# A change to a kernel

A Trainium2 kernel in Tile for eight cores. Each change is traced through the code before it is run; then its result is given, and at the end why.

## The inputs

From the reference program:

~~~python
D_MODEL = 1024
BATCH = 1
SEQ = 512
DEPTH = 2
ATT_HEADS = 8
ATT_HEAD_DIM = 64
ATT_ROPE_DIM = ATT_HEAD_DIM // 4
ATT_ROPE_THETA = 500000.0
DILATED_GROUPS = ((128, 1), (512, 4), (2048, 16))
RET_HEADS = 8
RET_QK_DIM = 64
RET_V_DIM = 2 * RET_QK_DIM
RET_THETA = 10000.0
RET_CHUNK = 128
D_FF = 4 * D_MODEL
PLE_DIM = 256
NORM_EPS = 1e-6
GN_EPS = 1e-5
MASK_VALUE = -1e30
ATT_W = ATT_HEADS * ATT_HEAD_DIM
RET_QK_W = RET_HEADS * RET_QK_DIM
RET_V_W = RET_HEADS * RET_V_DIM
IN_SPLITS = (ATT_W, ATT_W, ATT_W, RET_QK_W, RET_QK_W, RET_V_W, RET_V_W, D_MODEL, D_MODEL)
IN_WIDTH = sum(IN_SPLITS)
kernel_name = "hybrid_dilated_attn_retention_block"
_drawn_inputs = setup_float32
def setup_float32(seed: int = 0) -> dict:
    key = jax.random.key(0)
    ks = jax.random.split(key, 16)
    def dense(k, shape, fan_in):
        return jax.random.normal(k, shape, jnp.float32) * (fan_in ** -0.5)
    def gain(k):
        return 1.0 + 0.05 * jax.random.normal(k, (DEPTH, D_MODEL), jnp.float32)
    expo = 5.0 + jnp.arange(RET_HEADS, dtype=jnp.float32)
    base_logit = jnp.log(jnp.exp2(expo) - 1.0)
    ret_decay_logit = base_logit[None, None, :] + 0.1 * jax.random.normal(ks[10], (DEPTH, 2, RET_HEADS), jnp.float32)
    return {
        "x": jax.random.normal(ks[0], (BATCH, SEQ, D_MODEL), jnp.float32),
        "p": jax.random.normal(ks[1], (DEPTH, BATCH, SEQ, PLE_DIM), jnp.float32),
        "w_in": dense(ks[2], (DEPTH, D_MODEL, IN_WIDTH), D_MODEL),
        "w_att_out": dense(ks[3], (DEPTH, ATT_W, D_MODEL), ATT_W),
        "w_ret_out": dense(ks[4], (DEPTH, RET_V_W, D_MODEL), RET_V_W),
        "w_out": dense(ks[5], (DEPTH, D_MODEL, D_MODEL), D_MODEL),
        "w_mlp_up": dense(ks[6], (DEPTH, D_MODEL, D_FF), D_MODEL),
        "w_mlp_down": dense(ks[7], (DEPTH, D_FF, D_MODEL), D_FF),
        "w_ple_gate": dense(ks[8], (DEPTH, D_MODEL, D_MODEL), D_MODEL),
        "w_ple_proj": dense(ks[9], (DEPTH, PLE_DIM, D_MODEL), PLE_DIM),
        "ret_decay_logit": ret_decay_logit,
        "norm_mix_pre": gain(ks[11]),
        "norm_mix_post": gain(ks[12]),
        "norm_mlp_pre": gain(ks[13]),
        "norm_mlp_post": gain(ks[14]),
        "norm_ple": gain(ks[15]),
    }
def setup_float32(seed=0):
    import zlib
    import numpy as np
    out = dict(_drawn_inputs(seed))
    spreads = {}
    factors = {}
    for name, (base, spread) in spreads.items():
        noise = np.random.default_rng([zlib.crc32(name.encode()), seed]).standard_normal(out[name].shape)
        drawn = base * np.exp(spread * noise) if base else spread * noise
        out[name] = __import__('jax').numpy.asarray(drawn.astype(out[name].dtype))
    for name, factor in factors.items():
        out[name] = (out[name] * factor).astype(out[name].dtype)
    return out
def setup_inputs():
    return {k: jnp.asarray(v).astype(jnp.bfloat16) for k, v in setup_float32(0).items()}
~~~

## The kernel

This version passes the check below. Parts that the changes do not touch are left out, as marked.

~~~python
import numpy as np
import ml_dtypes
from concourse import mybir
import concourse.bass as bass
AF = mybir.ActivationFunctionType
ALU = mybir.AluOpType
BF = mybir.dt.bfloat16
F32 = mybir.dt.float32
AX = ("core_a", "core_b", "hbm")
NEPS, GEPS = 1e-6, 1e-5
L, S, D = 2, 512, 1024
def input_shard_spec():
    return {
        "x": (None, AX, None),
        "p": (None, None, AX, None),
        "w_mlp_up": (None, None, AX),
        "w_mlp_down": (None, AX, None),
        "ret_decay_logit": (None, None, AX),
    }
def _tables():
    pos = np.arange(S).reshape(8, 2, 32).transpose(1, 0, 2).reshape(-1).astype(np.float64)
    cosA = np.ones((128, S))
# ... lines 23 to 53 left out
def kernel(tc, ins, outs):
    nc = tc.nc
    G = [list(range(8))]
    V, A, T, PO = nc.vector, nc.scalar, nc.tensor, nc.gpsimd
# ... lines 58 to 63 left out
    with ExitStack() as es:
        cp = es.enter_context(tc.sbuf_pool(name="consts", bufs=1))
        wp = es.enter_context(tc.sbuf_pool(name="w", bufs=1))
        ap = es.enter_context(tc.sbuf_pool(name="act", bufs=1))
        sp = es.enter_context(tc.sbuf_pool(name="small", bufs=2))
        pf = es.enter_context(tc.psum_pool(name="pf", bufs=5))
        pt = es.enter_context(tc.psum_pool(name="pt", bufs=2))
        pk = es.enter_context(tc.psum_pool(name="pk", bufs=1))
        ET = mybir.EngineType
        es.enter_context(tc.manual_schedule(engines={ET.PE, ET.Activation, ET.DVE, ET.SP}))
        def load(o, i, eng=None):
            (eng or nc.sync).dma_start(out=o, in_=i)
        GR = range(2)
        xb = [cp.tile([128, 256], BF, name=f"xb{g}") for g in GR]
        for g in GR:
            for q in range(4):
                load(xb[g][32 * q:32 * q + 32, :], ins["x"][0, 32 * g:32 * g + 32, 256 * q:256 * q + 256], (nc.sync, A)[g])
        cb = cp.tile([128, 2368], BF, name="cb")
        load(cb[:, 0:320], dbf[:, 0:320], A)
        pre = cp.tile([128, 2], F32, name="pre")
        V.memset(pre[:], 0.0)
        A.activation(out=pre[:], in_=pre[:], func=AF.Exp)
        lnm = cp.tile([128, 3, 384], F32, name="lnm")
        ident, perm = cb[:, 0:128], cb[:, 128:256]
        sel = cb[:, 256:320].rearrange("p (b m) -> p b m", b=2)
        cosq, sinq, cosk, sink = (cb[:, 320 + 512 * i:832 + 512 * i] for i in range(4))
        nhalf = cp.tile([128, 4], F32, name="nhalf")
        V.memset(nhalf[:], -0.5)
        itab = cp.tile([128, 128], F32, name="itab")
        PO.iota(itab[:], pattern=[[1, 128]], base=128, channel_multiplier=-1, allow_small_or_imprecise_dtypes=True)
        dl = cp.tile([128, 4], BF, name="dl")
        load(dl[:], ins["ret_decay_logit"].rearrange("a b c -> (a b c)").unsqueeze(0).to_broadcast([128, 4]), PO)
        load(cb[:, 320:2368], dbf[:, 320:2368], PO)
        dtab = cp.tile([128, 800], F32, name="dtab")
        for q in range(4):
            PO.iota(dtab[32 * q:32 * q + 32], pattern=[[1, 800]], base=-288 - 64 * q, channel_multiplier=-1, allow_small_or_imprecise_dtypes=True)
        wz = cp.tile([128, 384], BF, name="wz")
        V.memset(wz[:], 0.0)
        m4 = cp.tile([128, 128], F32, name="m4")
        V.tensor_scalar(out=m4[:], in0=itab[:], scalar1=128.0, scalar2=1.0 / D, op0=ALU.is_equal, op1=ALU.mult)
        mt = cp.tile([128, 128], F32, name="mt")
        for o in (32.0, 64.0, 96.0, 160.0, 192.0, 224.0):
            V.tensor_scalar(out=mt[:], in0=itab[:], scalar1=o, scalar2=1.0 / D, op0=ALU.is_equal, op1=ALU.mult)
            V.tensor_tensor(out=m4[:], in0=m4[:], in1=mt[:], op=ALU.add)
        gate_t = cp.tile([1, 32], BF, name="gate_t")
        misc = pk.tile([128, 512], F32, name="misc")
        cnt = {"gate": 0, "stat": 0}
        def gate(t):
            i = cnt["gate"]
            cnt["gate"] += 1
            load(gate_t[0:1, i:i + 1], t)
        def warm(n):
            for _ in range(n):
                T.matmul(misc[:, 128:512], lhsT=wz[:, 0:128], rhs=wz[:], start=True, stop=True)
        gains = {}
        def load_gain(l, nm):
            t = wp.tile([128, 256], BF, name=f"g_{nm}", tag=f"g_{nm}")
            for q in range(4):
                load(t[32 * q:32 * q + 32, :], ins[nm][l, 256 * q:256 * q + 256].unsqueeze(0).to_broadcast([32, 256]))
            gains[nm] = t
        W = {}
        WIN = ((0, 64, 0), (1536, 64, 64), (512, 64, 128), (2048, 64, 192), (1024, 64, 640), (2560, 128, 704),
               (3584, 128, 256), (4608, 256, 384))
        def win_tile():
            return wp.tile([128, 8, 832], BF, name="win", tag="win")
        def load_win(w, l, lo, hi):
            src = ins["w_in"][l]
            for base, wd, dst in WIN[lo:hi]:
                load(w[:, :, dst:dst + wd], src[:, bass.ds(pid * wd + base, wd)].rearrange("(k p) n -> p k n", p=128))
        def load_big(l, key, nm, kt, n, ch, order=None, new=True):
            if new:
                W[key] = wp.tile([128, kt, n], BF, name=key, tag={"wout": "wsq", "wgate": "wsq"}.get(key, key))
            w = W[key]
            src = ins[nm][l].rearrange("(k p) n -> p k n", p=128)
            for k in (order or range(0, kt, ch)):
                load(w[:, k:k + ch, :], src[:, k:k + ch, :])
        load_gain(0, "norm_mix_pre")
        win = win_tile()
        load_win(win, 0, 0, 4)
        def full():
            return pf.tile([128, 512], F32, name="mm", tag="mm")
        def half():
            return full()[:, 0:256]
        def means(s, n=1):
            i = cnt["stat"] % 32
            cnt["stat"] += 1
            ps = misc[:, 4 * i:4 * i + n]
            T.matmul(ps, lhsT=m4[:], rhs=s, start=True, stop=True)
            return ps
        def small(nm, n=1):
            return sp.tile([128, n], F32, name=nm, tag=nm, bufs=4)
        def sq_sum(src, acc=None, scale=1.0):
            junk = sp.tile([128, 256], BF, name="junk", tag="junk", bufs=2)
            if acc is None:
                acc = small("ss")[:]
            A.activation(out=junk[:], in_=src, func=AF.Square, scale=scale, accum_out=acc)
            return acc
        def powr(x, n=1):
            r = small("pw", 4)
            PO.tensor_tensor(out=r[:, 0:n], in0=x, in1=nhalf[:, 0:n], op=ALU.pow)
            return r
        def plus_eps(ps, n=1):
            x = small("rx", 2)
            V.tensor_scalar(out=x[:, 0:n], in0=ps, scalar1=NEPS, scalar2=None, op0=ALU.add)
            return x[:, 0:n]
        KO = (0, 2, 4, 6, 1, 3, 5, 7)
        JS = (slice(0, 128), slice(128, 256))
        def transpose_u(u, uT, j, eng):
            tp = pt.tile([128, 4, 32], BF, name="tp", tag="tp")
            T.transpose(tp[:].rearrange("p q r -> p (q r)"), u[:, JS[j]], ident)
            if eng is A:
                A.copy(out=uT[:, j], in_=tp[:])
            else:
                V.tensor_copy(out=uT[:, j], in_=tp[:])
        def utiles():
            return sp.tile([128, 256], BF, name="u", tag="u", bufs=4), sp.tile([128, 2, 4, 32], BF, name="uT", tag="uT", bufs=4)
        def views(uT):
            return [uT[:, j, q] for j in range(2) for q in range(4)]
        def gather2(srcs, dsts):
            with tc.collective(replica_groups=G, shared_outs=[d[:] for d in dsts], sems=len(dsts)) as cc:
                incs = []
                for s, t, d in zip(cc.sems, srcs, dsts):
                    incs.append(cc.remote_dma_broadcast_einops(d[:], t, remote_sem=s, repeat="R p f -> S p R f"))
                for s, d, i in zip(cc.sems, dsts, incs):
                    cc.wait_inc(s, i, acquire=[d[:]])
        def gather_u(uT, g):
            uas = [ap.tile([128, 8, 128], BF, name=f"ua{g}{j}", tag=f"ua{g}{j}", bufs=2) for j in range(2)]
            gather2([uT[:, j].rearrange("p q r -> p (q r)") for j in range(2)], uas)
            return [u[:, :, 32 * q:32 * q + 32] for u in uas for q in range(4)]
        def row_mm(ps, lts, w, kks, order):
            for kk in kks:
                for q in range(4):
                    T.matmul(ps[32 * q:32 * q + 32, 0:256], lhsT=lts[kk], rhs=w[:, order[kk], 256 * q:256 * q + 256],
                             start=kk == 0, stop=kk == 7, tile_position=(0, 32 * q))
        def scaled_u(h, r, gain):
            u, uT = utiles()
            for j in range(2):
                V.scalar_tensor_tensor(out=u[:, JS[j]], in0=h[:, JS[j]], scalar=r, in1=gain[:, JS[j]], op0=ALU.mult, op1=ALU.mult)
            return u, uT
        warm(9)
        ssx = sp.tile([128, 2], F32, name="ssx")
        for g in GR:
            sq_sum(xb[g][:], ssx[:, g:g + 1])
        lg = cp.tile([128, 4], F32, name="lg")
        t0 = cp.tile([128, 4], F32, name="lg0")
        t1 = cp.tile([128, 4], F32, name="lg1")
        V.tensor_copy(out=lg[:], in_=dl[:])
        V.tensor_scalar(out=t0[:], in0=lg[:], scalar1=0.0, scalar2=None, op0=ALU.min)
        V.scalar_tensor_tensor(out=t1[:], in0=t0[:], scalar=2.0, in1=lg[:], op0=ALU.mult, op1=ALU.subtract)
        A.activation(out=t1[:], in_=t1[:], func=AF.Exp)
        rx = powr(plus_eps(means(ssx[:], 2), 2), 2)
        warm(3)
        ua = []
        for g in GR:
            u, uT = scaled_u(xb[g], rx[:, g:g + 1], gains["norm_mix_pre"])
            transpose_u(u, uT, 0, A)
            transpose_u(u, uT, 1, (A, V)[g])
            ua.append(gather_u(uT, g))
        V.tensor_scalar(out=t1[:], in0=t1[:], scalar1=1.0, scalar2=None, op0=ALU.add)
        A.activation(out=t1[:], in_=t1[:], func=AF.Ln)
        gate(uT[0:1, 1, 3, 0:1])
        load_win(win, 0, 4, 6)
        load(lnm[:].rearrange("p g n -> p (g n)"), dff[:, :])
        load_win(win, 0, 6, 7)
        load_win(win, 0, 7, 8)
        h = []
        for g in GR:
            hx = ap.tile([128, 256], F32, name=f"h{g}", tag=f"h{g}", bufs=2)
            V.tensor_copy(out=hx[:], in_=xb[g][:])
            h.append(hx)
        V.tensor_tensor(out=lg[:], in0=t0[:], in1=t1[:], op=ALU.subtract)
        nlg = cp.tile([128, 4], F32, name="nlg")
        V.tensor_scalar(out=nlg[:], in0=lg[:], scalar1=-1.0, scalar2=None, op0=ALU.mult)
        def decay(l):
            e = cp.tile([128, 800], F32, name=f"E{l}", tag="E")
            V.tensor_scalar(out=e[:], in0=dtab[:], scalar1=nlg[:, 2 * l + 1:2 * l + 2], scalar2=None, op0=ALU.mult)
            V.scalar_tensor_tensor(out=e[:], in0=dtab[:], scalar=lg[:, 2 * l:2 * l + 1], in1=e[:], op0=ALU.mult, op1=ALU.min)
            A.activation(out=e[:], in_=e[:], func=AF.Exp)
            return e
        def dist(tab, b):
            o = 288 - 256 * (b % 2) - 32 * (b // 2)
            return tab[:, o:o + 512].rearrange("p (c g r) -> p g c r", g=2, r=32)
        def gcr(t):
            return t.rearrange("p (g c r) -> p g c r", g=2, r=32)
        E = [decay(0)]
        warm(5)
        COL = {"A": 0, "B": 128, "G": 256, "a": 384, "b": 512}
        def phase(win):
            return {
                "win": win, "ps": {},
                "x": [sp.tile([128, 512], BF, name="rp_x", tag="rp_x") for _ in range(2)],
                "qk": [ap.tile([128, 512], BF, name=nm, tag=nm) for nm in ("qT", "kT")],
                "va": ap.tile([128, 4, 2, 64], BF, name="va", tag="va"),
                "vr": ap.tile([128, 4, 128], BF, name="vr", tag="vr"),
                "sg": ap.tile([128, 512], F32, name="sg", tag="sg"),
                "sng": ap.tile([128, 8, 2, 64], BF, name="sng", tag="sng"),
            }
        def gs(g):
            return slice(256 * g, 256 * g + 256)
        def proj(P, nm, g, k0, k1):
            if k0 == 0:
                P["ps"][nm, g] = half()
            ps = P["ps"][nm, g]
            for kk in range(k0, k1):
                T.matmul(ps[:], lhsT=P["win"][:, KO[kk], COL[nm]:COL[nm] + 128], rhs=ua[g][kk], start=kk == 0, stop=kk == 7)
        def ab_evac(P, i, g):
            A.copy(out=P["x"][i][:, gs(g)], in_=P["ps"]["AB"[i], g][:])
        def rope_mm(P, i, g):
            P["ps"]["s", i, g] = sw = half()
            T.matmul(sw[:], lhsT=perm, rhs=P["x"][i][:, gs(g)], start=True, stop=True)
        def rope_dve(P, i, g):
            x, sw = P["x"][i], P["ps"]["s", i, g]
            cos, sin = ((cosq, sinq), (cosk, sink))[i]
            a = sp.tile([128, 256], BF, name="rp_a", tag="rp_a")
            V.tensor_tensor(out=a[:], in0=x[:, gs(g)], in1=cos[:, gs(g)], op=ALU.mult)
            b = sp.tile([128, 256], BF, name="rp_b", tag="rp_b")
            V.tensor_tensor(out=b[:], in0=sw[:], in1=sin[:, gs(g)], op=ALU.mult)
            V.tensor_tensor(out=P["qk"][i][:, gs(g)], in0=a[:], in1=b[:], op=ALU.add)
        def vproj(P, g, hb, k0=0, k1=8):
            if hb == 0 and k0 == 0:
                P["ps"]["v", g] = full()[:, 0:384].rearrange("p (b n) -> p b n", b=2)
            for kk in range(k0, k1):
                for o in range(4):
                    T.matmul(P["ps"]["v", g][32 * o:32 * o + 32, hb], lhsT=ua[g][kk][:, 4 * hb + o, :], rhs=P["win"][:, KO[kk], 640:832],
                             start=kk == 0, stop=kk == 7, tile_position=(0, 32 * o))
        def vevac(P, g):
            pv = P["ps"]["v", g]
            A.copy(out=P["vr"][:, 2 * g:2 * g + 2], in_=pv[:, :, 64:192])
            for dup in range(2):
                A.copy(out=P["va"][:, 2 * g:2 * g + 2, dup], in_=pv[:, :, 0:64])
        def g_act(P, g):
            P["ps"]["t", g] = tg = sp.tile([128, 256], F32, name="tgr", tag="tgr", bufs=3)
            A.activation(out=tg[:], in_=P["ps"]["G", g][:], func=AF.Tanh, scale=0.5)
        def g_dve(P, g):
            V.scalar_tensor_tensor(out=P["sg"][:, gs(g)], in0=P["ps"]["t", g][:], scalar=1.0, in1=P["ps"]["G", g][:], op0=ALU.add, op1=ALU.mult)
        def gab_act(P, i, g):
            A.activation(out=P["sng"][:, :, i, 32 * g:32 * g + 32], in_=P["ps"]["ab"[i], g][:].rearrange("p (s r) -> p s r", s=8), func=AF.Tanh, scale=0.5)
        P = phase(win)
        for g in GR:
            for k0, k1 in ((0, 4), (4, 8)):
                proj(P, "A", g, k0, k1)
                proj(P, "B", g, k0, k1)
            ab_evac(P, 0, g)
            ab_evac(P, 1, g)
            if g == 0:
                rope_mm(P, 0, 0)
                rope_mm(P, 1, 0)
                rope_dve(P, 0, 0)
                rope_dve(P, 1, 0)
        early = set()
        load_big(0, "watt", "w_att_out", 4, 1024, 1)
        load_big(0, "wret", "w_ret_out", 8, 1024, 1)
        load_gain(0, "norm_mix_post")
        load_gain(0, "norm_mlp_pre")
        word = (0, 2, 4, 6, 1, 3, 5, 7)
        for l in range(L):
            last = l + 1 == L
            if l:
                gate(ua_gate)
                load_big(l, "wret", "w_ret_out", 8, 1024, 1, order=range(4, 8), new=False)
                load_gain(l, "norm_mix_post")
                load_gain(l, "norm_mlp_pre")
            load_big(l, "wout", "w_out", 8, 1024, 1, order=word[:8 if l else 3])
            if l:
                for k0, k1 in ((0, 4), (4, 8)):
                    proj(P, "A", 1, k0, k1)
                    proj(P, "B", 1, k0, k1)
                ab_evac(P, 0, 1)
                ab_evac(P, 1, 1)
            else:
                vproj(P, 0, 0)
                vproj(P, 0, 1)
                vevac(P, 0)
            rope_mm(P, 0, 1)
            rope_dve(P, 0, 1)
            vproj(P, 1, 0)
            rope_mm(P, 1, 1)
            rope_dve(P, 1, 1)
            vproj(P, 1, 1)
            vevac(P, 1)
            qT, kT = P["qk"]
            va, vr, sg, sng = P["va"], P["vr"], P["sg"], P["sng"]
            sna = ap.tile([128, 8, 64], BF, name="sna", tag="sna")
            snr = ap.tile([128, 8, 64], BF, name="snr", tag="snr")
            AT = [None] * 4
# ... lines 349 to 351 left out
            def qk_mm(b):
                qps[b] = full()
                T.matmul(qps[b][:], lhsT=qT[0:64, b * 128:b * 128 + 128], rhs=kT[0:64, :], start=True, stop=True)
                rps[b] = full()
                T.matmul(rps[b][:], lhsT=kT[64:128, b * 128:b * 128 + 128], rhs=qT[64:128, :], start=True, stop=True)
            def mask_max(b):
                sm = sp.tile([128, 512], F32, name="sm", tag="sm")
                nmax = small("nmax")
                lo, g = 128 - 128 * (b % 2), 1 - b // 2
                V.tensor_tensor_reduce(out=sm[:].rearrange("p (g n) -> p g n", g=2), in0=qps[b][:].rearrange("p (g n) -> p g n", g=2),
                                       in1=lnm[:, g:g + 2, lo:lo + 256], scale=-1.0, scalar=3.0e38,
                                       op0=ALU.add, op1=ALU.min, accum_out=nmax[:])
                sms[b] = (sm, nmax)
            def expo(b):
                sm, nmax = sms[b]
                pe = sp.tile([128, 512], BF, name="pe", tag="pe")
                rs = small("rs")
                A.activation(out=pe[:], in_=sm[:], func=AF.Exp, scale=-1.0, bias=nmax[:], accum_out=rs[:])
                pes[b] = (pe, rs)
            def decay_mul(b):
                at = ap.tile([128, 512], BF, name="AT", tag="AT", bufs=4)
                V.tensor_tensor(out=gcr(at[:]), in0=gcr(rps[b][:]), in1=dist(E[l], b), op=ALU.mult)
                AT[b] = at
            def norm_diag(b):
                ri = small("ri")
                V.reciprocal(out=ri[:], in_=pes[b][1][:])
                d = sp.tile([128, 128], BF, name="dg", tag="dg")
                V.tensor_scalar(out=d[:], in0=ident, scalar1=ri[:, 0:1], scalar2=None, op0=ALU.mult)
                dg[b] = d
            tps, PTs = {}, {}
            def probs_t(b):
                tp = pt.tile([128, 4, 128], F32, name="tp", tag="tp")
                for kb in range(4):
                    T.matmul(tp[:, kb], lhsT=pes[b][0][:, kb * 128:kb * 128 + 128], rhs=dg[b][:], start=True, stop=True)
                tps[b] = tp
            def probs_c(b):
                PT = sp.tile([128, 4, 128], BF, name="PT", tag="PT")
                A.copy(out=PT[:], in_=tps[b][:])
                PTs[b] = PT
            def pv_mm(b):
                if b == 0:
                    st["ops"] = full()
                ops = st["ops"]
                for kb in range(4):
                    T.matmul(ops[:, b * 128:b * 128 + 128], lhsT=va[:, kb].rearrange("p a b -> p (a b)"), rhs=PTs[b][:, kb], start=kb == 0, stop=kb == 3)
            def fill(nm, g, k0, k1):
                if (nm, g) not in early:
                    proj(P, nm, g, k0, k1)
# ... lines 400 to 440 left out
            nb = sp.tile([128, 4], F32, name="nb", tag="nb")
            z = sp.tile([128, 4, 128], BF, name="z", tag="z", bufs=1)
# ... lines 443 to 457 left out
            for p in range(2):
                bst = sp.tile([128, 2, 6], F32, name="st", tag="st")
                mv = sp.tile([128, 2, 2], F32, name="mv", tag="mv")
# ... lines 461 to 464 left out
                gx = sp.tile([128, 2], F32, name="gx", tag="gx")
                V.tensor_scalar(out=gx[:], in0=mv[:, :, 1], scalar1=GEPS, scalar2=None, op0=ALU.add)
                gr = sp.tile([128, 2], BF, name="gr", tag="gr")
# ... lines 468 to 475 left out
            for p in range(2):
                dgr = sp.tile([128, 2, 128], BF, name="dgr", tag="dgr")
# ... lines 478 to 480 left out
            zt = pt.tile([128, 4, 128], F32, name="tp", tag="tp")
# ... lines 482 to 488 left out
            rca = ap.tile([128, 8, 64], BF, name="rca", tag="rca")
            rcr = ap.tile([128, 8, 64], BF, name="rcr", tag="rcr")
            rcg = ap.tile([128, 8, 2, 64], BF, name="rcg", tag="rcg")
            with tc.collective(replica_groups=G, shared_outs=[rca[:], rcr[:], rcg[:]], sems=3) as cc:
                def send(i, s_, d_):
                    return cc.remote_dma_broadcast_einops(d_, s_, remote_sem=cc.sems[i], rearrange="R p S f -> S p R f")
                i0 = send(0, sna[:], rca[:])
                cc.wait_inc(cc.sems[0], i0, acquire=[rca[:]])
                i1 = send(1, snr[:], rcr[:])
                cc.wait_inc(cc.sems[1], i1, acquire=[rcr[:]])
                i2 = send(2, sng[:].rearrange("p s a r -> p s (a r)"), rcg[:].rearrange("p s a r -> p s (a r)"))
                cc.wait_inc(cc.sems[2], i2, acquire=[rcg[:]])
            gate(snr[0:1, 0, 0:1])
            if not l:
                load_big(l, "wout", "w_out", 8, 1024, 1, order=word[3:], new=False)
            load_big(l, "wproj", "w_ple_proj", 2, 1024, 1)
            pb = wp.tile([64, 256], BF, name="pb", tag="pb")
# ... lines 506 to 510 left out
            ak = sp.tile([128, 4, 64], BF, name="ak", tag="ak")
# ... lines 512 to 529 left out
            g12 = sp.tile([128, 256], F32, name="g12", tag="g12", bufs=1)
            hg = [sp.tile([128, 256], F32, name=f"hg{g}", tag=f"hg{g}", bufs=1) for g in GR]
# ... lines 532 to 534 left out
            for i in range(2):
                gt = rcg[:, :, i, :]
                mA = sp.tile([128, 4, 64], F32, name="mA", tag="mA")
                mB = sp.tile([128, 4, 64], F32, name="mB", tag="hp")
                mT = sp.tile([128, 4, 64], BF, name=f"mT{i}", tag=f"mT{i}")
# ... lines 540 to 545 left out
            MO = (0, 2, 4, 6, 1, 3, 5, 7)
# ... lines 547 to 551 left out
            for g in GR:
                ss.append(sq_sum(ys[g][:, 0:256]))
                t = sp.tile([128, 256], F32, name="t2", tag="t2")
                V.tensor_tensor(out=t[:], in0=ys[g][:, 0:256], in1=g12[:], op=ALU.mult)
                t2_.append(t)
            for g in GR:
                warm(1)
                r.append(powr(plus_eps(means(ss[g]))))
                t = sp.tile([128, 256], F32, name="t1", tag="t1")
                V.tensor_tensor(out=t[:], in0=ys[g][:, 0:256], in1=g1[:], op=ALU.mult)
                t1_.append(t)
            warm(3)
            ua2 = []
            for g in GR:
                u, uT = utiles()
                for j in range(2):
                    V.scalar_tensor_tensor(out=u[:, JS[j]], in0=t2_[g][:, JS[j]], scalar=r[g][:, 0:1], in1=hg[g][:, JS[j]], op0=ALU.mult, op1=ALU.add)
                transpose_u(u, uT, 0, A)
                transpose_u(u, uT, 1, A)
                ua2.append(gather_u(uT, g))
            gate(uT[0:1, 1, 3, 0:1])
            load_big(l, "wdn", "w_mlp_down", 4, 1024, 1)
            load_big(l, "wgate", "w_ple_gate", 8, 1024, 1)
            hn = []
            q4s = sp.tile([128, 4], F32, name="q4s", tag="q4s")
            for g in GR:
                t = ap.tile([128, 256], F32, name=f"h{g}", tag=f"h{g}", bufs=2)
                V.scalar_tensor_tensor(out=t[:], in0=t1_[g][:], scalar=r[g][:, 0:1], in1=h[g][:], op0=ALU.mult, op1=ALU.add)
                hn.append(t)
                sq_sum(t[:], q4s[:, g:g + 1])
            h = hn
            tp = pt.tile([128, 2, 64], BF, name="tp", tag="tp")
            for j in range(2):
                T.transpose(tp[:, j], pb[:, j * 128:j * 128 + 128], ident[0:64, 0:64])
            pT = sp.tile([128, 2, 64], BF, name="pT", tag="pT")
# ... lines 587 to 596 left out
            hid = [ap.tile([128, 4, 256], BF, name=f"hid{g}", tag=f"hid{g}") for g in GR]
            part = [[ap.tile([128, 2, 512], BF, name=f"part{g}{hf}", tag=f"part{g}{hf}") for hf in range(2)] for g in GR]
            rsd = [[ap.tile([128, n, 512], BF, name=f"rsd{g}{i}", tag=f"rsd{g}{i}") for i, n in enumerate((2, 1, 1))] for g in GR]
            pss = {}
            def up(g, j, ft):
                if j == 0:
                    pss[g, ft] = half()
                for kk in range(4 * j, 4 * j + 4):
                    T.matmul(pss[g, ft][:], lhsT=W["wup"][:, KO[kk], ft * 128:ft * 128 + 128],
                             rhs=ua2[g][kk].rearrange("p s (b a) -> p b s a", b=2), start=kk == 0, stop=kk == 7)
            def relu2(g, ft):
                rl = sp.tile([128, 256], BF, name="rl", tag="rl", bufs=3)
                A.activation(out=rl[:], in_=pss[g, ft][:], func=AF.Relu)
                V.tensor_tensor(out=hid[g][:, ft], in0=rl[:], in1=rl[:], op=ALU.mult)
            def down(ps, g, hf, rb, fts, c=None):
                lo = 512 * hf + (256 * c if c else 0)
                n = 512 if c is None else 256
                for ft in fts:
                    T.matmul(ps[:, 0:n], lhsT=hid[g][:, ft, rb * 128:rb * 128 + 128], rhs=W["wdn"][:, ft, lo:lo + n], start=ft == 0, stop=ft == 3)
            def evac(eng, g, hf, rb, ps, c=None):
                o = part[g][hf][:, rb] if c is None else part[g][hf][:, rb, gs(c)]
                i = ps[:] if c is None else ps[:, 0:256]
                if eng is A:
                    A.copy(out=o, in_=i)
                else:
                    V.tensor_copy(out=o, in_=i)
            def rs_send(g, sel_):
                srcs = (part[g][0][:], part[g][1][:, 0:1], part[g][1][:, 1:2])
                with tc.collective(replica_groups=G, shared_outs=[rsd[g][i][:] for i in sel_], sems=len(sel_)) as cc:
                    incs = []
                    for s, i in zip(cc.sems, sel_):
                        incs.append(cc.remote_dma_broadcast_einops(rsd[g][i][:], srcs[i], remote_sem=s, rearrange="R (S a) b n -> S (R a) b n"))
                    for s, i, inc in zip(cc.sems, sel_, incs):
                        cc.wait_inc(s, inc, acquire=[rsd[g][i][:]])
            def rs_sum(g, hf):
                for rb in range(2):
                    src = rsd[g][0][:, rb] if hf == 0 else rsd[g][1 + rb][:, 0]
                    for c in range(2):
                        q = 2 * hf + c
                        T.matmul(ys[g][32 * q:32 * q + 32, 0:256], lhsT=sel[:, rb], rhs=src[:, gs(c)], start=rb == 0, stop=rb == 1, tile_position=(0, 32 * q))
            for ft in range(4):
                up(0, 0, ft)
            q4 = means(q4s[:], 4)
            x2 = sp.tile([128, 4], F32, name="x2", tag="x2")
            e2 = sp.tile([128, 2], F32, name="e2", tag="e2")
            x24 = sp.tile([128, 2], F32, name="x24", tag="x24")
# ... lines 643 to 646 left out
            x24 = sp.tile([128, 2], F32, name="x24", tag="x24")
            V.tensor_scalar(out=x24[:], in0=x2[:, 0:2], scalar1=4.0, scalar2=None, op0=ALU.mult)
            h16 = []
            for g in GR:
                t = sp.tile([128, 256], BF, name="u", tag="u", bufs=4)
# ... lines 652 to 654 left out
            for g in GR:
                t = ap.tile([128, 256], F32, name=f"pl{g}", tag=f"pl{g}")
# ... lines 657 to 661 left out
            for g in GR:
                t = sp.tile([128, 256], F32, name=f"hpl{g}", tag=f"hg{g}", bufs=1)
# ... lines 664 to 683 left out
                    evac(engs[3 + c], g, 1, 1, ps, c)
                    if c == 0 and mid[2]:
                        mid[2]()
            hT = []
            def hT_make(g):
                t = sp.tile([128, 2, 4, 32], BF, name=f"hT{g}", tag=f"hT{g}", bufs=1)
                transpose_u(h16[g], t, 0, A)
                transpose_u(h16[g], t, 1, A)
                hT.append(views(t))
            down_all(0)
            rs_send(0, (0, 1, 2))
            gate(part[0][1][0:1, 1, 0:1])
            if not last:
                win = win_tile()
                load_win(win, l + 1, 0, 6)
# ... lines 699 to 706 left out
            def gate_h(g):
                ps = full()
                row_mm(ps, hT[g], W["wgate"], range(8), KO)
                t = sp.tile([128, 256], F32, name="g1s", tag="t1")
                A.copy(out=t[:], in_=ps[:, 0:256])
                g1s[g] = t
            def ple_t(g):
                s3[g] = sp.tile([128, 4], F32, name="s3", tag="s3")
                tbs[g], tTs[g] = utiles()
                for j in range(2):
                    V.tensor_tensor(out=tbs[g][:, JS[j]], in0=ys[g][:, JS[j]], in1=gm[:, JS[j]], op=ALU.mult)
                sq_sum(ys[g][:, 0:256], s3[g][:, 0:1])
            def ple_tT(g):
                transpose_u(tbs[g], tTs[g], 0, A)
                transpose_u(tbs[g], tTs[g], 1, V)
                jk = sp.tile([128, 256], F32, name="jk", tag="t2")
                V.tensor_tensor_reduce(out=jk[:], in0=h[g][:], in1=tbs[g][:], scale=8.0, scalar=0.0, op0=ALU.mult, op1=ALU.add, accum_out=s3[g][:, 1:2])
                sq_sum(tbs[g][:], s3[g][:, 2:3], 2.0)
            def ple_stat(g):
                st4 = means(s3[g][:, 0:3], 3)
                s4 = sp.tile([128, 4], F32, name="s4", tag="s4")
# ... lines 728 to 733 left out
                hps[g] = sp.tile([128, 256], F32, name="hp", tag="hp")
# ... lines 735 to 739 left out
            def ple_g(g, kks):
                if kks[0] == 0:
                    gps[g] = half()
                row_mm(gps[g], views(tTs[g]), W["wgate"], kks, KO)
            def ple_fin(g):
                V.scalar_tensor_tensor(out=g1s[g][:], in0=gps[g][:], scalar=s_[g][:, 0:1], in1=g1s[g][:], op0=ALU.mult, op1=ALU.add)
                tg = sp.tile([128, 256], F32, name="tg", tag="tgr", bufs=3)
                A.activation(out=tg[:], in_=g1s[g][:], func=AF.Tanh, scale=rr[g][:, 0:1])
                V.tensor_tensor(out=tg[:], in0=tg[:], in1=pl[g][:], op=ALU.mult)
                if last:
                    t = ap.tile([128, 256], BF, name=f"hb{g}")
                    V.tensor_tensor(out=t[:], in0=tg[:], in1=hps[g][:], op=ALU.add)
                    hb[g] = t
                else:
                    t = ap.tile([128, 256], F32, name=f"h{g}", tag=f"h{g}", bufs=2)
                    V.tensor_tensor(out=t[:], in0=tg[:], in1=hps[g][:], op=ALU.add)
                    h[g] = t
                    ss[g] = sq_sum(t[:])
            def out_rows(g):
                oa = wp.tile([128, 16, 256], BF, name=f"oa{g}", tag=("watt", "wup")[g])[:, 0:8]
                gather2([hb[g][:]], [oa])
                for q in range(4):
                    load(out[0].rearrange("(s g r) n -> r g s n", s=8, g=2)[:, g, :, 256 * q:256 * q + 256], oa[32 * q:32 * q + 32], (nc.sync, A)[q % 2] if g else nc.sync)
            rn = {}
            def next_r(g):
                if not last:
                    rn[g] = powr(plus_eps(means(ss[g])))
            uTs = {}
            def next_u(g):
                if last:
                    out_rows(g)
                    return
                u, uT = scaled_u(h[g], rn[g][:, 0:1], gains["norm_mix_pre"])
                transpose_u(u, uT, 0, A)
                transpose_u(u, uT, 1, A)
                uTs[g] = uT
                ua[g] = gather_u(uT, g)
            up(1, 1, 0)
            relu2(1, 0)
            up(1, 1, 1)
# ... lines 780 to 797 left out
            if not last:
# ... lines 799 to 802 left out
                P = phase(win)
# ... lines 804 to 823 left out
            if not last:
# ... lines 825 to 832 left out
                ua_gate = uTs[1][0:1, 1, 3, 0:1]
                proj(P, "G", 0, 0, 8)
                g_act(P, 0)
                for i in range(2):
                    rope_dve(P, i, 0)
                g_dve(P, 0)
            else:
                next_u(1)
~~~

## The check

Each version is built for the chip and then run in the instruction-level simulator with its race detector on. The run must end, and the outputs must be finite and agree with the reference within bounds. A version can fail by a data race, a semaphore race, a deadlock, NaN or inf, wrong values, a read of memory that it has not written, or a refusal by the build. The simulator fills memory that was never written with NaN and refuses most reads of bytes that still belong to an earlier tile. Tile gives a tile its slot at its first write; tiles of one tag take their slots in the order in which the code first writes them, while other ready work may be reordered; a deadlock over slots is found when the kernel is built.

## Change 1, to the kernel above

~~~diff
--- before.py
+++ after.py
@@ -74,10 +74,9 @@
         def load(o, i, eng=None):
             (eng or nc.sync).dma_start(out=o, in_=i)
         GR = range(2)
-        xb = [cp.tile([128, 256], BF, name=f"xb{g}") for g in GR]
-        for g in GR:
-            for q in range(4):
-                load(xb[g][32 * q:32 * q + 32, :], ins["x"][0, 32 * g:32 * g + 32, 256 * q:256 * q + 256], (nc.sync, A)[g])
+        xh = wp.tile([128, 512], BF, name="xh", tag="xh")
+        for hf in range(2):
+            load(xh[hf * 64:hf * 64 + 64, :], ins["x"][0, :, hf * 512:hf * 512 + 512], (nc.sync, A)[hf])
         cb = cp.tile([128, 2368], BF, name="cb")
         load(cb[:, 0:320], dbf[:, 0:320], A)
         pre = cp.tile([128, 2], F32, name="pre")
@@ -99,12 +98,15 @@
             PO.iota(dtab[32 * q:32 * q + 32], pattern=[[1, 800]], base=-288 - 64 * q, channel_multiplier=-1, allow_small_or_imprecise_dtypes=True)
         wz = cp.tile([128, 384], BF, name="wz")
         V.memset(wz[:], 0.0)
+        m2 = cp.tile([128, 128], F32, name="m2")
         m4 = cp.tile([128, 128], F32, name="m4")
-        V.tensor_scalar(out=m4[:], in0=itab[:], scalar1=128.0, scalar2=1.0 / D, op0=ALU.is_equal, op1=ALU.mult)
         mt = cp.tile([128, 128], F32, name="mt")
-        for o in (32.0, 64.0, 96.0, 160.0, 192.0, 224.0):
+        def add_diag(o, a, b):
             V.tensor_scalar(out=mt[:], in0=itab[:], scalar1=o, scalar2=1.0 / D, op0=ALU.is_equal, op1=ALU.mult)
-            V.tensor_tensor(out=m4[:], in0=m4[:], in1=mt[:], op=ALU.add)
+            V.tensor_tensor(out=a[:], in0=b[:], in1=mt[:], op=ALU.add)
+        V.tensor_scalar(out=m2[:], in0=itab[:], scalar1=128.0, scalar2=1.0 / D, op0=ALU.is_equal, op1=ALU.mult)
+        add_diag(64.0, m2, m2)
+        add_diag(192.0, m2, m2)
         gate_t = cp.tile([1, 32], BF, name="gate_t")
         misc = pk.tile([128, 512], F32, name="misc")
         cnt = {"gate": 0, "stat": 0}
@@ -137,18 +139,20 @@
             src = ins[nm][l].rearrange("(k p) n -> p k n", p=128)
             for k in (order or range(0, kt, ch)):
                 load(w[:, k:k + ch, :], src[:, k:k + ch, :])
-        load_gain(0, "norm_mix_pre")
+        gh = wp.tile([128, 512], BF, name="gh", tag="gh")
+        for hf in range(2):
+            load(gh[hf * 64:hf * 64 + 64, :], ins["norm_mix_pre"][0, hf * 512:hf * 512 + 512].unsqueeze(0).to_broadcast([64, 512]))
         win = win_tile()
         load_win(win, 0, 0, 4)
         def full():
             return pf.tile([128, 512], F32, name="mm", tag="mm")
         def half():
             return full()[:, 0:256]
-        def means(s, n=1):
+        def means(s, n=1, m=None):
             i = cnt["stat"] % 32
             cnt["stat"] += 1
             ps = misc[:, 4 * i:4 * i + n]
-            T.matmul(ps, lhsT=m4[:], rhs=s, start=True, stop=True)
+            T.matmul(ps, lhsT=(m or m4)[:], rhs=s, start=True, stop=True)
             return ps
         def small(nm, n=1):
             return sp.tile([128, n], F32, name=nm, tag=nm, bufs=4)
@@ -186,9 +190,23 @@
                     incs.append(cc.remote_dma_broadcast_einops(d[:], t, remote_sem=s, repeat="R p f -> S p R f"))
                 for s, d, i in zip(cc.sems, dsts, incs):
                     cc.wait_inc(s, i, acquire=[d[:]])
-        def gather_u(uT, g):
-            uas = [ap.tile([128, 8, 128], BF, name=f"ua{g}{j}", tag=f"ua{g}{j}", bufs=2) for j in range(2)]
-            gather2([uT[:, j].rearrange("p q r -> p (q r)") for j in range(2)], uas)
+        class Exchange:
+            def __init__(self, dsts):
+                self.cm = tc.collective(replica_groups=G, shared_outs=[d[:] for d in dsts], sems=len(dsts))
+                self.cc = self.cm.__enter__()
+                self.i = 0
+            def send(self, dst, src, **pattern):
+                s = self.cc.sems[self.i]
+                self.i += 1
+                inc = self.cc.remote_dma_broadcast_einops(dst, src, remote_sem=s, **pattern)
+                self.cc.wait_inc(s, inc, acquire=[dst])
+            def close(self):
+                self.cm.__exit__(None, None, None)
+        def ua_tiles(g):
+            return [ap.tile([128, 8, 128], BF, name=f"ua{g}{j}", tag=f"ua{g}{j}", bufs=2) for j in range(2)]
+        def gather_u(X, uT, uas):
+            for j in range(2):
+                X.send(uas[j][:], uT[:, j].rearrange("p q r -> p (q r)"), repeat="R p f -> S p R f")
             return [u[:, :, 32 * q:32 * q + 32] for u in uas for q in range(4)]
         def row_mm(ps, lts, w, kks, order):
             for kk in kks:
@@ -201,9 +219,9 @@
                 V.scalar_tensor_tensor(out=u[:, JS[j]], in0=h[:, JS[j]], scalar=r, in1=gain[:, JS[j]], op0=ALU.mult, op1=ALU.mult)
             return u, uT
         warm(9)
-        ssx = sp.tile([128, 2], F32, name="ssx")
-        for g in GR:
-            sq_sum(xb[g][:], ssx[:, g:g + 1])
+        ssx = small("ss")
+        xj = sp.tile([128, 512], BF, name="xj", tag="pe")
+        A.activation(out=xj[:], in_=xh[:], func=AF.Square, accum_out=ssx[:])
         lg = cp.tile([128, 4], F32, name="lg")
         t0 = cp.tile([128, 4], F32, name="lg0")
         t1 = cp.tile([128, 4], F32, name="lg1")
@@ -211,26 +229,35 @@
         V.tensor_scalar(out=t0[:], in0=lg[:], scalar1=0.0, scalar2=None, op0=ALU.min)
         V.scalar_tensor_tensor(out=t1[:], in0=t0[:], scalar=2.0, in1=lg[:], op0=ALU.mult, op1=ALU.subtract)
         A.activation(out=t1[:], in_=t1[:], func=AF.Exp)
-        rx = powr(plus_eps(means(ssx[:], 2), 2), 2)
+        rx = powr(plus_eps(means(ssx[:], 1, m2)))
         warm(3)
-        ua = []
-        for g in GR:
-            u, uT = scaled_u(xb[g], rx[:, g:g + 1], gains["norm_mix_pre"])
-            transpose_u(u, uT, 0, A)
-            transpose_u(u, uT, 1, (A, V)[g])
-            ua.append(gather_u(uT, g))
+        K0 = (0, 4, 1, 5, 2, 6, 3, 7)
+        xu = sp.tile([128, 512], BF, name="xu", tag="pe")
+        xT = [ap.tile([128, 2, 64], BF, name=f"xT{i}", tag=("qT", "kT", "va", "vr")[i]) for i in range(4)]
+        for a, b in ((0, 128), (128, 256), (256, 512)):
+            V.scalar_tensor_tensor(out=xu[:, a:b], in0=xh[:, a:b], scalar=rx[:, 0:1], in1=gh[:, a:b], op0=ALU.mult, op1=ALU.mult)
+        for i in range(4):
+            tp = pt.tile([128, 2, 64], BF, name="tp", tag="tp")
+            T.transpose(tp[:].rearrange("p h r -> p (h r)"), xu[:, i * 128:i * 128 + 128], ident)
+            if i % 2:
+                V.tensor_copy(out=xT[i][:], in_=tp[:])
+            else:
+                A.copy(out=xT[i][:], in_=tp[:])
+        xas = [ap.tile([128, 8, 128], BF, name=f"xa{i}", tag=("part00", "part01", "part10", "part11")[i]) for i in range(4)]
+        gather2([t[:].rearrange("p k r -> p (k r)") for t in xT], xas)
+        xvs = [x[:, :, 64 * j:64 * j + 64] for x in xas for j in range(2)]
+        ua = [[x[:, :, 32 * g:32 * g + 32] for x in xvs] for g in GR]
         V.tensor_scalar(out=t1[:], in0=t1[:], scalar1=1.0, scalar2=None, op0=ALU.add)
         A.activation(out=t1[:], in_=t1[:], func=AF.Ln)
-        gate(uT[0:1, 1, 3, 0:1])
+        gate(xT[3][0:1, 1, 0:1])
         load_win(win, 0, 4, 6)
         load(lnm[:].rearrange("p g n -> p (g n)"), dff[:, :])
         load_win(win, 0, 6, 7)
         load_win(win, 0, 7, 8)
-        h = []
+        xb = [sp.tile([128, 256], BF, name=f"xb{g}", tag="u", bufs=4) for g in GR]
         for g in GR:
-            hx = ap.tile([128, 256], F32, name=f"h{g}", tag=f"h{g}", bufs=2)
-            V.tensor_copy(out=hx[:], in_=xb[g][:])
-            h.append(hx)
+            for q in range(4):
+                load(xb[g][32 * q:32 * q + 32, :], ins["x"][0, 32 * g:32 * g + 32, 256 * q:256 * q + 256])
         V.tensor_tensor(out=lg[:], in0=t0[:], in1=t1[:], op=ALU.subtract)
         nlg = cp.tile([128, 4], F32, name="nlg")
         V.tensor_scalar(out=nlg[:], in0=lg[:], scalar1=-1.0, scalar2=None, op0=ALU.mult)
@@ -246,11 +273,14 @@
         def gcr(t):
             return t.rearrange("p (g c r) -> p g c r", g=2, r=32)
         E = [decay(0)]
+        add_diag(32.0, m4, m2)
+        for o in (96.0, 160.0, 224.0):
+            add_diag(o, m4, m4)
         warm(5)
         COL = {"A": 0, "B": 128, "G": 256, "a": 384, "b": 512}
-        def phase(win):
+        def phase(win, ko=KO):
             return {
-                "win": win, "ps": {},
+                "win": win, "ps": {}, "ko": ko,
                 "x": [sp.tile([128, 512], BF, name="rp_x", tag="rp_x") for _ in range(2)],
                 "qk": [ap.tile([128, 512], BF, name=nm, tag=nm) for nm in ("qT", "kT")],
                 "va": ap.tile([128, 4, 2, 64], BF, name="va", tag="va"),
@@ -265,7 +295,7 @@
                 P["ps"][nm, g] = half()
             ps = P["ps"][nm, g]
             for kk in range(k0, k1):
-                T.matmul(ps[:], lhsT=P["win"][:, KO[kk], COL[nm]:COL[nm] + 128], rhs=ua[g][kk], start=kk == 0, stop=kk == 7)
+                T.matmul(ps[:], lhsT=P["win"][:, P["ko"][kk], COL[nm]:COL[nm] + 128], rhs=ua[g][kk], start=kk == 0, stop=kk == 7)
         def ab_evac(P, i, g):
             A.copy(out=P["x"][i][:, gs(g)], in_=P["ps"]["AB"[i], g][:])
         def rope_mm(P, i, g):
@@ -284,7 +314,7 @@
                 P["ps"]["v", g] = full()[:, 0:384].rearrange("p (b n) -> p b n", b=2)
             for kk in range(k0, k1):
                 for o in range(4):
-                    T.matmul(P["ps"]["v", g][32 * o:32 * o + 32, hb], lhsT=ua[g][kk][:, 4 * hb + o, :], rhs=P["win"][:, KO[kk], 640:832],
+                    T.matmul(P["ps"]["v", g][32 * o:32 * o + 32, hb], lhsT=ua[g][kk][:, 4 * hb + o, :], rhs=P["win"][:, P["ko"][kk], 640:832],
                              start=kk == 0, stop=kk == 7, tile_position=(0, 32 * o))
         def vevac(P, g):
             pv = P["ps"]["v", g]
@@ -298,18 +328,19 @@
             V.scalar_tensor_tensor(out=P["sg"][:, gs(g)], in0=P["ps"]["t", g][:], scalar=1.0, in1=P["ps"]["G", g][:], op0=ALU.add, op1=ALU.mult)
         def gab_act(P, i, g):
             A.activation(out=P["sng"][:, :, i, 32 * g:32 * g + 32], in_=P["ps"]["ab"[i], g][:].rearrange("p (s r) -> p s r", s=8), func=AF.Tanh, scale=0.5)
-        P = phase(win)
+        P = phase(win, K0)
+        for k0, k1 in ((0, 2), (2, 4), (4, 8)):
+            for nm in "AB":
+                for g in GR:
+                    proj(P, nm, g, k0, k1)
+        for i in range(2):
+            for g in GR:
+                ab_evac(P, i, g)
+        h = []
         for g in GR:
-            for k0, k1 in ((0, 4), (4, 8)):
-                proj(P, "A", g, k0, k1)
-                proj(P, "B", g, k0, k1)
-            ab_evac(P, 0, g)
-            ab_evac(P, 1, g)
-            if g == 0:
-                rope_mm(P, 0, 0)
-                rope_mm(P, 1, 0)
-                rope_dve(P, 0, 0)
-                rope_dve(P, 1, 0)
+            hx = ap.tile([128, 256], F32, name=f"h{g}", tag=f"h{g}", bufs=2)
+            V.tensor_copy(out=hx[:], in_=xb[g][:])
+            h.append(hx)
         early = set()
         load_big(0, "watt", "w_att_out", 4, 1024, 1)
         load_big(0, "wret", "w_ret_out", 8, 1024, 1)
@@ -331,7 +362,11 @@
                 ab_evac(P, 0, 1)
                 ab_evac(P, 1, 1)
             else:
+                rope_mm(P, 0, 0)
+                rope_dve(P, 0, 0)
                 vproj(P, 0, 0)
+                rope_mm(P, 1, 0)
+                rope_dve(P, 1, 0)
                 vproj(P, 0, 1)
                 vevac(P, 0)
             rope_mm(P, 0, 1)
@@ -562,13 +597,16 @@
                 t1_.append(t)
             warm(3)
             ua2 = []
+            uas = [ua_tiles(g) for g in GR]
+            X = Exchange(uas[0] + uas[1])
             for g in GR:
                 u, uT = utiles()
                 for j in range(2):
                     V.scalar_tensor_tensor(out=u[:, JS[j]], in0=t2_[g][:, JS[j]], scalar=r[g][:, 0:1], in1=hg[g][:, JS[j]], op0=ALU.mult, op1=ALU.add)
                 transpose_u(u, uT, 0, A)
                 transpose_u(u, uT, 1, A)
-                ua2.append(gather_u(uT, g))
+                ua2.append(gather_u(X, uT, uas[g]))
+            X.close()
             gate(uT[0:1, 1, 3, 0:1])
             load_big(l, "wdn", "w_mlp_down", 4, 1024, 1)
             load_big(l, "wgate", "w_ple_gate", 8, 1024, 1)
@@ -622,12 +660,8 @@
                     V.tensor_copy(out=o, in_=i)
             def rs_send(g, sel_):
                 srcs = (part[g][0][:], part[g][1][:, 0:1], part[g][1][:, 1:2])
-                with tc.collective(replica_groups=G, shared_outs=[rsd[g][i][:] for i in sel_], sems=len(sel_)) as cc:
-                    incs = []
-                    for s, i in zip(cc.sems, sel_):
-                        incs.append(cc.remote_dma_broadcast_einops(rsd[g][i][:], srcs[i], remote_sem=s, rearrange="R (S a) b n -> S (R a) b n"))
-                    for s, i, inc in zip(cc.sems, sel_, incs):
-                        cc.wait_inc(s, inc, acquire=[rsd[g][i][:]])
+                for i in sel_:
+                    X.send(rsd[g][i][:], srcs[i], rearrange="R (S a) b n -> S (R a) b n")
             def rs_sum(g, hf):
                 for rb in range(2):
                     src = rsd[g][0][:, rb] if hf == 0 else rsd[g][1 + rb][:, 0]
@@ -684,6 +718,11 @@
                     evac(engs[3 + c], g, 1, 1, ps, c)
                     if c == 0 and mid[2]:
                         mid[2]()
+            if last:
+                uas = [[wp.tile([128, n, 256], BF, name=f"oa{g}", tag=t)[:, 0:8]] for g, (n, t) in enumerate(((16, "watt"), (32, "wret")))]
+            else:
+                uas = [ua_tiles(g) for g in GR]
+            X = Exchange(rsd[0] + rsd[1] + uas[0] + uas[1])
             hT = []
             def hT_make(g):
                 t = sp.tile([128, 2, 4, 32], BF, name=f"hT{g}", tag=f"hT{g}", bufs=1)
@@ -756,8 +795,8 @@
                     h[g] = t
                     ss[g] = sq_sum(t[:])
             def out_rows(g):
-                oa = wp.tile([128, 16, 256], BF, name=f"oa{g}", tag=("watt", "wup")[g])[:, 0:8]
-                gather2([hb[g][:]], [oa])
+                oa = uas[g][0]
+                X.send(oa, hb[g][:], repeat="R p f -> S p R f")
                 for q in range(4):
                     load(out[0].rearrange("(s g r) n -> r g s n", s=8, g=2)[:, g, :, 256 * q:256 * q + 256], oa[32 * q:32 * q + 32], (nc.sync, A)[q % 2] if g else nc.sync)
             rn = {}
@@ -773,7 +812,7 @@
                 transpose_u(u, uT, 0, A)
                 transpose_u(u, uT, 1, A)
                 uTs[g] = uT
-                ua[g] = gather_u(uT, g)
+                ua[g] = gather_u(X, uT, uas[g])
             up(1, 1, 0)
             relu2(1, 0)
             up(1, 1, 1)
@@ -838,3 +877,4 @@
                 g_dve(P, 0)
             else:
                 next_u(1)
+            X.close()
~~~

### Trace

1. The diff, in order.
   - `xh` [128,512] in `wp` replaces the early loads of the two `xb` tiles.
   - `m2` is added. `m4` is built from it later, by `add_diag` after `decay(0)`.
   - `gh` [128,512] replaces the layer 0 `norm_mix_pre` gain.
   - `means` takes a matrix argument.
   - Class `Exchange`, `ua_tiles` and a new `gather_u` replace one collective per gather.
   - The first norm uses `xj` and `xu` (tag `pe`), `xT` (tags `qT`, `kT`, `va`, `vr`) and `xas` (tags `part00` to `part11`).
   - `xb` moves to tag `u` and is loaded later; `h` is filled later.
   - `phase` carries `ko`; `proj` and `vproj` read it. The first projections and ropes are reordered.
   - Two `Exchange` objects per layer carry the `ua2` gathers, `rs_send`, `next_u` and `out_rows`. The output tiles use tags `watt` and `wret`.

2. Input layout. For `hf=0` partitions 0..63 hold the core's 64 rows, columns 0..511; for `hf=1` partitions 64..127 hold the same rows, columns 512..1023. `gh` has the same split, so `xh[:, a:b]` and `gh[:, a:b]` name the same columns. Both start at partition 0, so the quadrant warning for two SBUF inputs does not arise. Ranges 0..128, 128..256 and 256..512 cover `xu` fully.

3. Does `m2` give the row mean? `itab` is 128 + column − partition. Values 128, 64 and 192 are differences 0, −64 and +64, so each output partition sums p and its partner 64 away, times 1/1024. `ssx[p]` is a sum over 512 columns, and the two make 1024. `xj` is only a sink. The result is right on both halves.

4. Does `m4` arrive complete? `add_diag(32.0, m4, m2)` writes every element of `m4` before anything reads it; 96, 160 and 224 follow. The set becomes {128, 64, 192, 32, 96, 160, 224}, exactly the old one. The only earlier `means` passes `m2`; the next use of `m4` is in the layer loop. `mt` is rewritten each call and Tile orders that. The old `m4` build is gone, with no remaining early reader.

5. K order. `tp[c, h*64+r]` is column h·512 + i·128 + c of row r, so half h of `xT[i]` is weight tile 4h+i. `xvs` runs i then j: kk=0 is tile 0, kk=1 is tile 4, kk=5 is tile 6, kk=7 is tile 7. `K0 = (0, 4, 1, 5, 2, 6, 3, 7)` gives the same: `K0[5]` is 6. The slice 64j+32g picks rows 32g..32g+31. Each view is [128,8,32], N=256 as before. `fill` reaches `proj`, which reads `P["ko"]`; the later `phase(win)` falls back to `KO`, which fits `ua` from `gather_u`.

6. Reused tags at the start. `xT` is 256 bytes per partition, under the 1024 of `qT`. Its readers are the sends and `gate(xT[3][0:1, 1, 0:1])`; the later `qT`, `kT`, `va` and `vr` get their first writes in `rope_dve` and `vevac`, which depend on the gathered data. `xas` is 8·128·2 = 2048 bytes, equal to `part`. Its last readers are the layer 0 projections, which precede the MLP evacuations. `pe` has two slots and holds `xj` and `xu`; the first `pe` of `expo` follows. Could a new `part` write wait on something behind itself? No reader of `xas` depends on `part`, so no cycle.

7. PSUM and queue order in layer 0. `mm` has 5 slots. First writes: A0, A1, B0, B1, then rope (0,0) in the fifth, `v` 0 after A0's copy, rope (1,0) after A1's, rope (0,1) after B0's, `v` 1 after B1's, rope (1,1) after the fifth is read. The four copies stand on ScalarE before `vevac`. Each accumulation pair is split 0–2, 2–4, 4–8 in its own bank, with start only at kk=0; the Trainium skill states that a first matmul clears only its own bank, so interleaving four tiles is safe. Vector meets the `hx` copies before any rope; these wait for the `xb` loads on SP, which sit behind a gate needing only `xT[3]`, already produced. That closes.

8. Lost producers. `gains["norm_mix_pre"]` is no longer set up front. Its reader is `scaled_u` in `next_u`, run in layer 0 for layer 1's gain. The load of that gain lies in left-out lines; layer 0's gain could not have served a passing version there, so the load is elsewhere. `xb` is written by 4 loads per g, 32 rows and 256 columns each, before its copy, in the q layout the rest uses.

9. First `Exchange` of a layer: 4 destinations, 4 semaphores. `ua_tiles` gives order ua00, ua01, ua10, ua11; `self.i` goes 0, 1, 2, 3, each semaphore used once with its own wait before the data are acquired. A receiver therefore never shares a semaphore between two sends. All cores run the same sequence, so the index agrees. `X.close()` comes after both g.

10. Second `Exchange`: six `rsd` tiles plus four `ua` tiles (layer 0) or two `oa` tiles (layer 1), 10 or 8 semaphores. `rs_send(0, (0, 1, 2))` takes 0..2; group 1's three and the `next_u` or `out_rows` sends take the rest in the order of their calls, 3..9 or 3..7, if the left-out calls send each part once as their six waits require. Every send has one index, none runs past the end.

11. Can opening that early deadlock on slots? Tag `ua` has two slots. Layer 0 no longer uses them for the first gather, so `ua2` takes one and next `ua` the other while `up(1, ...)` still reads `ua2`. In layer 1, `ua2` takes the first slot, whose readers ended in layer 0. The `rsd` of layer 1 follows the `rs_sum` reads of layer 0. No needed release lies after the opening.

12. Output tiles. With an early opening, `wup` would still be read by `up(1, ...)`; the code now names `wret`. 32·256·2 = 16384 bytes equals `wret`'s 8·1024·2, and 16·256·2 = 8192 equals `watt`. Both weights of layer 1 are consumed by the output projections before the MLP. `out_rows` sends [128,256] into [128,8,256] and reads back only that after the wait.

13. Send then wait, one at a time, instead of all sends first: does it block? Wait i needs only send i of each core, whose source (`part`, `uT` or `hb`) does not depend on send i+1. It costs time. In `next_u`, both `uT` halves are made before either send. Space grows by about 1.5 KiB (`xh`, `gh`, `m2` less the old `xb`), and the total cannot be formed from the printed lines.

14. Forecast. No certain fault was found. The riskiest new access is the remote write into `oa1` in the `wret` slot, opened before the MLP's down projection; it is closed by `wret`'s last matmuls standing earlier in the layer and by the wait in `X.send`. The residual doubt is a collective held open across much compute, with up to 10 semaphores. The version should pass.

Verdict before the run: it passes the check (chance of passing: 73 in 100).

### Result

The version passed the check.

## Why change 1 passed

A near version deadlocked:

~~~text
concourse.bass_interp.DeadlockException: Deadlock detected!
Tile oa1_2488 (needed by I-2489, InstRemoteDMABroadcastHostgenTriggerAnt from kernel.py::196) is waiting for a slot of tag 'wup' of pool 'w' (bufs=1); all of that tag's slots are held by wup_2089.
If the tiles on a line above must be live at the same time, raise bufs= for their tag or give some of them another tag.
Core 0, ins I-2521, InstRemoteDMABroadcastHostgenTriggerAnt from kernel.py::201 deadlocked waiting for instruction I-2489, InstRemoteDMABroadcastHostgenTriggerAnt from kernel.py::196 to complete in instruction I-2521
[cut]
~~~

From that version to this one:

~~~diff
--- before.py
+++ after.py
@@ -720,5 +720,5 @@
                         mid[2]()
             if last:
-                uas = [[wp.tile([128, 16, 256], BF, name=f"oa{g}", tag=("watt", "wup")[g])[:, 0:8]] for g in GR]
+                uas = [[wp.tile([128, n, 256], BF, name=f"oa{g}", tag=t)[:, 0:8]] for g, (n, t) in enumerate(((16, "watt"), (32, "wret")))]
             else:
                 uas = [ua_tiles(g) for g in GR]
~~~

The weakest place is the second `Exchange` in the last layer. It is opened before `down_all(0)`, and its `shared_outs` already includes the output tiles `uas[0] + uas[1]`, so `oa1` needs its slot at the opening, not in `out_rows`.

The near version gave `oa1` the tag `wup`. Yet `up(1, 1, 0)` and `up(1, 1, 1)`, which read `W["wup"]`, stand after the opening. The message says that `oa1_2488`, needed by I-2489, waits for tag `wup`, held by `wup_2089` with bufs=1, and that I-2521 waits for I-2489. Counted from the hunk header `@@ -186,9 +190,23 @@`, kernel.py line 196 is the opening (`self.cc = self.cm.__enter__()`) and line 201 is the send in `Exchange.send`, so I-2489 belongs to the opening and I-2521 to a send. The rest of the cycle is cut; likely the remaining `wup` readers stand, in fixed engine order, behind work that needs those sends.

The hunk puts `oa1` in tag `wret`: 32·256·2 = 16384 bytes, the same as `wret`'s 8·1024·2. By the roles of the weights, `wret` and `watt` serve the mixer's output, before the MLP, so their slots are free at the opening. Those matmuls are in left-out lines.

The rule comes from the message and the code: with bufs=1 a tile waits for the old tile's last reader, so that reader must not depend on the new tile. The deadlocked build gives no program. This pass is of the simulator; no chip run is shown.

The trace in hindsight. Step 12 decided it: it named `wup` as still read by `up(1, ...)` at an early opening and checked that `wret` fits, 16384 against 16384 bytes. The near version's message confirms the first half.

Step 13 is false where it says of sending then waiting that "It costs time": `wait_inc` by default executes nothing and holds no engine, so alternating it with the sends adds no blocking. Its 1.5 KiB recounts: 1024 + 1024 + 512 − 1024 = 1536 bytes.

Steps 8 (the later gain load), 10 (six `rsd` sends) and 12 (the last reads of `watt` and `wret`) rested on left-out lines. The pass settles, for the simulator, the doubts over space and over a collective held open with 10 semaphores.

To carry over. When a change opens a collective earlier, with output tiles in its `shared_outs` that reuse a weight's bufs=1 tag, check that the weight's last reader comes before the opening rather than only before the send.
